# Feed-forward stage: a pipelined final token chunk (per-tile last products, roots, gain and stores, residual rows loaded into idle buffers) and re-spaced operand splitting

A Trainium2 kernel in raw Bass, reviewed for correctness before it was run.

## The reference

~~~python
import jax, jax.numpy as jnp
from jax import lax
import numpy as np
D_MODEL = 1024
BATCH = 1
SEQ = 2048
DEPTH = 1
CHUNK = 64
HEAD_DIM = 64
EPS = 1e-6
A_HEADS = 8
A_KV_HEADS = 2
A_GROUP = A_HEADS // A_KV_HEADS
WINDOW = 128
WINDOW_CHUNKS = WINDOW // CHUNK
B_HEADS = 8
Q_RANK = 256
KV_RANK = 128
IDX_HEADS = 4
IDX_DIM = 64
TOPK_MAX = 256
B_QBLOCK = 128
D_MIX = A_HEADS * HEAD_DIM + B_HEADS * HEAD_DIM
D_FF = -(-8 * D_MODEL // (3 * 256)) * 256
IN_SIZES = (A_HEADS * HEAD_DIM,
            A_KV_HEADS * HEAD_DIM,
            A_KV_HEADS * HEAD_DIM,
            Q_RANK,
            KV_RANK,
            IDX_DIM,
            IDX_HEADS)
D_IN = sum(IN_SIZES)
kernel_name = "hymba_swa_sink_dsa_alibi_sandwich_adaln"
def rms_norm(x, g):
    xf = x.astype(jnp.float32)
    y = xf * lax.rsqrt(jnp.mean(xf * xf, axis=-1, keepdims=True) + EPS)
    return (y * g.astype(jnp.float32)).astype(x.dtype)
def alibi_slopes(n):
    return 2.0 ** (-8.0 * jnp.arange(1, n + 1, dtype=jnp.float32) / n)
def sliding_window_sink_attention(q, k, v, sinks, slopes):
    B, T = q.shape[:2]
    NC = T // CHUNK
    W = WINDOW_CHUNKS
    qc = q.reshape(B, NC, CHUNK, A_KV_HEADS, A_GROUP, HEAD_DIM)
    def band(t):
        tc = t.reshape(B, NC, CHUNK, A_KV_HEADS, HEAD_DIM)
        tp = jnp.pad(tc, ((0, 0), (W - 1, 0), (0, 0), (0, 0), (0, 0)))
        return jnp.concatenate([tp[:, i:i + NC] for i in range(W)], axis=2)
    kb, vb = band(k), band(v)
    logits = jnp.einsum('bnqgrd,bnkgd->bngrqk', qc, kb).astype(jnp.float32) * (HEAD_DIM ** -0.5)
    qi = jnp.arange(CHUNK)
    kj = jnp.arange(W * CHUNK)
    dist = jnp.abs((W - 1) * CHUNK + qi[:, None] - kj[None, :]).astype(jnp.float32)
    logits = logits - slopes.reshape(A_KV_HEADS, A_GROUP)[:, :, None, None] * dist
    valid = (jnp.arange(NC)[:, None] * CHUNK + kj[None, :]) >= (W - 1) * CHUNK
    logits = jnp.where(valid[None, :, None, None, None, :], logits, -jnp.inf)
    sink = sinks.astype(jnp.float32).reshape(A_KV_HEADS, A_GROUP)[None, None, :, :, None, None]
    m = jnp.maximum(jnp.max(logits, axis=-1, keepdims=True), sink)
    p = jnp.exp(logits - m)
    denom = jnp.sum(p, axis=-1, keepdims=True) + jnp.exp(sink - m)
    probs = (p / denom).astype(v.dtype)
    out = jnp.einsum('bngrqk,bnkgd->bnqgrd', probs, vb)
    return out.reshape(B, T, A_HEADS * HEAD_DIM)
def dsa_sparse_attention(q, k, v, q_idx, k_idx, w_idx, slopes):
    B, T = q.shape[:2]
    L = T
    topk = min(TOPK_MAX, L // 4)
    nb = T // B_QBLOCK
    key_pos = jnp.arange(T)
    def to_blocks(a):
        return jnp.moveaxis(a.reshape(B, nb, B_QBLOCK, *a.shape[2:]), 1, 0)
    def block(args):
        blk, qb, qib, wb = args
        t_pos = blk * B_QBLOCK + jnp.arange(B_QBLOCK)
        chunk_end = (t_pos // CHUNK + 1) * CHUNK
        visible = key_pos[None, :] < chunk_end[:, None]
        dots = jax.nn.relu(jnp.einsum('bqhd,bsd->bqhs', qib, k_idx).astype(jnp.float32))
        score = jnp.einsum('bqh,bqhs->bqs', wb.astype(jnp.float32), dots)
        score = jnp.where(visible[None], score, -jnp.inf)
        _, idx = lax.top_k(score, topk)
        sel_valid = idx < chunk_end[None, :, None]
        kg = jax.vmap(lambda kk, ii: kk[ii])(k, idx)
        vg = jax.vmap(lambda vv, ii: vv[ii])(v, idx)
        logits = jnp.einsum('bqhd,bqkd->bhqk', qb, kg).astype(jnp.float32) * (HEAD_DIM ** -0.5)
        dist = jnp.abs(t_pos[None, :, None] - idx).astype(jnp.float32)
        logits = logits - slopes[None, :, None, None] * dist[:, None]
        logits = jnp.where(sel_valid[:, None], logits, -jnp.inf)
        probs = jax.nn.softmax(logits, axis=-1).astype(v.dtype)
        return jnp.einsum('bhqk,bqkd->bqhd', probs, vg)
    out = lax.map(block, (jnp.arange(nb), to_blocks(q), to_blocks(q_idx), to_blocks(w_idx)))
    return jnp.moveaxis(out, 0, 1).reshape(B, T, B_HEADS * HEAD_DIM)
def setup_inputs(seed: int = 0) -> dict:
    key = jax.random.key(seed)
    ks = jax.random.split(key, 20)
    f32 = jnp.float32
    def nrm(k, shape, scale):
        return jax.random.normal(k, shape, f32) * scale
    def gain(k, n):
        return 1.0 + 0.05 * jax.random.normal(k, (DEPTH, n), f32)
    return {
        "x": jax.random.normal(ks[0], (BATCH, SEQ, D_MODEL), f32),
        "c": jax.random.normal(ks[1], (BATCH, D_MODEL), f32),
        "w_ada": nrm(ks[2], (DEPTH, D_MODEL, 6 * D_MODEL), 0.5 * D_MODEL ** -0.5),
        "b_ada": nrm(ks[3], (DEPTH, 6 * D_MODEL), 0.01),
        "g_pre_mix": gain(ks[4], D_MODEL),
        "g_post_mix": gain(ks[5], D_MODEL),
        "w_in": nrm(ks[6], (DEPTH, D_MODEL, D_IN), D_MODEL ** -0.5),
        "q_norm_g": gain(ks[7], Q_RANK),
        "kv_norm_g": gain(ks[8], KV_RANK),
        "w_uq": nrm(ks[9], (DEPTH, Q_RANK, B_HEADS * HEAD_DIM), Q_RANK ** -0.5),
        "w_qidx": nrm(ks[10], (DEPTH, Q_RANK, IDX_HEADS * IDX_DIM), Q_RANK ** -0.5),
        "w_ukv": nrm(ks[11], (DEPTH, KV_RANK, 2 * HEAD_DIM), KV_RANK ** -0.5),
        "a_sinks": nrm(ks[12], (DEPTH, A_HEADS), 0.5),
        "w_o": nrm(ks[13], (DEPTH, D_MIX, D_MODEL), D_MIX ** -0.5),
        "g_pre_ffn": gain(ks[14], D_MODEL),
        "g_post_ffn": gain(ks[15], D_MODEL),
        "w_gate_up": nrm(ks[16], (DEPTH, D_MODEL, 2 * D_FF), D_MODEL ** -0.5),
        "w_down": nrm(ks[17], (DEPTH, D_FF, D_MODEL), D_FF ** -0.5),
    }
def reference(x, c, w_ada, b_ada, g_pre_mix, g_post_mix, w_in, q_norm_g, kv_norm_g,
              w_uq, w_qidx, w_ukv, a_sinks, w_o, g_pre_ffn, g_post_ffn, w_gate_up, w_down):
    B, T, _ = x.shape
    slopes_a = alibi_slopes(A_HEADS)
    slopes_b = alibi_slopes(B_HEADS)
    split_points = np.cumsum(IN_SIZES)[:-1]
    c_act = jax.nn.silu(c)
    for l in range(DEPTH):
        mod = c_act @ w_ada[l] + b_ada[l]
        sh1, sc1, gt1, sh2, sc2, gt2 = [m[:, None, :] for m in jnp.split(mod, 6, axis=-1)]
        h = rms_norm(x, g_pre_mix[l]) * (1.0 + sc1) + sh1
        proj = h @ w_in[l]
        qa, ka, va, cq, ckv, kidx, widx = jnp.split(proj, split_points, axis=-1)
        qa = qa.reshape(B, T, A_HEADS, HEAD_DIM)
        ka = ka.reshape(B, T, A_KV_HEADS, HEAD_DIM)
        va = va.reshape(B, T, A_KV_HEADS, HEAD_DIM)
        out_a = sliding_window_sink_attention(qa, ka, va, a_sinks[l], slopes_a)
        cq = rms_norm(cq, q_norm_g[l])
        qb = (cq @ w_uq[l]).reshape(B, T, B_HEADS, HEAD_DIM)
        qidx = (cq @ w_qidx[l]).reshape(B, T, IDX_HEADS, IDX_DIM)
        kvb = rms_norm(ckv, kv_norm_g[l]) @ w_ukv[l]
        kb, vb = kvb[..., :HEAD_DIM], kvb[..., HEAD_DIM:]
        widx = widx * (IDX_HEADS ** -0.5 * IDX_DIM ** -0.5)
        out_b = dsa_sparse_attention(qb, kb, vb, qidx, kidx, widx, slopes_b)
        mix = jnp.concatenate([out_a, out_b], axis=-1) @ w_o[l]
        x = x + gt1 * rms_norm(mix, g_post_mix[l])
        h2 = rms_norm(x, g_pre_ffn[l]) * (1.0 + sc2) + sh2
        gate, up = jnp.split(h2 @ w_gate_up[l], 2, axis=-1)
        f = (jax.nn.silu(gate) * up) @ w_down[l]
        x = x + gt2 * rms_norm(f, g_post_ffn[l])
    return x
_drawn_inputs = setup_inputs
def setup_inputs(seed=0):
    import zlib
    import numpy as np
    out = dict(_drawn_inputs(seed))
    spreads = {}
    factors = {'g_post_mix': 3.341,
     'kv_norm_g': 4.01,
     'a_sinks': 8.0,
     'g_pre_ffn': 3.076,
     'g_post_ffn': 3.94}
    for name, (base, spread) in spreads.items():
        noise = np.random.default_rng([zlib.crc32(name.encode()), seed]).standard_normal(out[name].shape)
        drawn = base * np.exp(spread * noise) if base else spread * noise
        out[name] = __import__('jax').numpy.asarray(drawn.astype(out[name].dtype))
    for name, factor in factors.items():
        out[name] = (out[name] * factor).astype(out[name].dtype)
    return out
~~~

## The kernel before

This version passed the check below.

Parts that the change does not touch are left out, as marked.

~~~python
from contextlib import ExitStack
import concourse.bass as bass
from concourse import mybir
F32 = mybir.dt.float32
F32R = mybir.dt.float32r
BF16 = mybir.dt.bfloat16
F16 = mybir.dt.float16
I32 = mybir.dt.int32
ALU = mybir.AluOpType
ACT = mybir.ActivationFunctionType
AX = mybir.AxisListType
P = 128
D = 1024
T = 2048
KD = D // P
CHUNK = 64
HD = 64
HEADS = 8
A_KV = 2
Q_RANK = 256
KV_RANK = 128
IDX_HEADS = 4
TOPK = 256
D_FF = 2816
KF = D_FF // P
D_IN = 1220
NB = T // P
EPS = 1e-6
SCALE = HD ** -0.5
IDX_SCALE = IDX_HEADS ** -0.5 * HD ** -0.5
BIG = 2.0 ** 100
LOWEST = -3.0e38
C_KA, C_VA, C_CQ, C_CKV, C_KI, C_WI = 512, 640, 768, 1024, 1152, 1216
BANK = 512
SLOPES = [2.0 ** (-8.0 * (h + 1) / HEADS) for h in range(HEADS)]
TOK = 512
NCHUNK = T // TOK
TPC = TOK // P
RING = 5
ROW = T - P
class Kept:
    def __init__(self, ctx, nc):
        def sb(name, shape, dt=F32):
            return ctx.enter_context(nc.sbuf_tensor(name, shape, dt))
        def sem(name):
            return ctx.enter_context(nc.semaphore(name))
# ... lines 47 to 53 left out
class OutputWeights:
    def __init__(self, ctx, nc, kept):
        self.rows = ctx.enter_context(nc.sbuf_tensor("rows_of_logits", [P, RING * ROW], F32))
        self.w_o = self.rows[:, 0:KD * D].rearrange("p (k n) -> p k n", n=D)
        self.mix0 = kept.row[:].rearrange("p (k t) -> p k t", t=P)
        self.wo_in = [ctx.enter_context(nc.semaphore("wo_in%d" % k)) for k in range(KD)]
        self.mix0_in = ctx.enter_context(nc.semaphore("mix0_in"))
class Resident:
    def __init__(self, ctx, nc, kept, later):
        def sb(name, shape):
            return ctx.enter_context(nc.sbuf_tensor(name, shape, F32))
# ... lines 65 to 75 left out
        self.weights_in = ctx.enter_context(nc.semaphore("weights_in"))
        self.w_in_loaded = ctx.enter_context(nc.semaphore("w_in_loaded"))
        self.x_loaded = ctx.enter_context(nc.semaphore("x_loaded"))
def modulation(nc, w, shared):
    with ExitStack() as ctx:
        def sb(name, shape, dt=F32):
            return ctx.enter_context(nc.sbuf_tensor(name, shape, dt))
        def sem(name):
            return ctx.enter_context(nc.semaphore(name))
        NCH = 2 * D // BANK
# ... lines 86 to 94 left out
        ps = ctx.enter_context(nc.psum_tensor("mod_ps", [P, NCH, BANK], F32))
# ... lines 96 to 105 left out
        def _(sp):
# ... lines 107 to 115 left out
            done = shared.weights_in
            sp.dma_start(shared.w_uq[:], w["w_uq"].rearrange("(k p) n -> p k n", p=P)).then_inc(done, 16)
            sp.dma_start(shared.w_qi[:], w["w_qidx"].rearrange("(k p) n -> p k n", p=P)).then_inc(done, 16)
            for i in range(2):
                sp.dma_start(shared.w_uk2[:, i * HD:(i + 1) * HD], w["w_ukv"][:, 0:HD]).then_inc(done, 16)
            sp.dma_start(shared.w_uv[:], w["w_ukv"][:, HD:]).then_inc(done, 16)
            sp.dma_start(shared.gq[:], w["q_norm_g"].partition_broadcast(P)).then_inc(done, 16)
            sp.dma_start(shared.gkv[:], w["kv_norm_g"].partition_broadcast(P)).then_inc(done, 16)
            sp.dma_start(shared.sink[:], w["a_sinks"].partition_broadcast(P)).then_inc(done, 16)
            sp.dma_start(shared.w_in[:], w["w_in"].rearrange("(k p) n -> p k n", p=P)
                         ).then_inc(shared.w_in_loaded, 16)
# ... lines 127 to 163 left out
SEARCH = [("bit", j) for j in range(32)] + [("ties", 0), ("ties", 1), ("bias", 0)]
ON_SCALAR = [("bit", j) for j in range(32)]
AFTER_SCALAR = [("above", 0), ("ties", 0), ("ties", 1), ("bias", 0)]
# ... lines 167 to 214 left out
MODS = 4
MOD_PARTS = 4
MOD_COLS = D // MOD_PARTS
MOD_GAINS = ("g_post_mix", None, "g_pre_ffn", "g_post_ffn")
# ... lines 219 to 267 left out
LAG = {"scalar": {"mod": 0, "transposes": 0, "proj": 0, "latent": 1, "latent_up": 1, "queries": 1},
       "vector": {"norm": 1, "latent": 2, "latent_up": 2, "queries": 2}}
WORK_USES = {"mod": lambda s: 1, "transposes": lambda s: 2, "proj": lambda s: (s[2] + 1) % 2, "latent": lambda s: 2,
             "latent_up": lambda s: 1, "queries": lambda s: 1,
             "scores": lambda s: IDX_HEADS}
SPLITS = {"latent": 2, "latent_up": 3, "queries": 2}
# ... lines 274 to 339 left out
def mixing(nc, w, shared):
    plan = Plan()
    with ExitStack() as ctx:
        def sb(name, shape, dt=F32):
            return ctx.enter_context(nc.sbuf_tensor(name, shape, dt))
        def psum(name, shape):
            return ctx.enter_context(nc.psum_tensor(name, shape, F32))
        def sem(name):
            return ctx.enter_context(nc.semaphore(name))
# ... lines 349 to 452 left out
        N_W = 8
        def row(i):
            k = i % RING
            if plan.heads[i][0:2] != ("B", NB - 1):
# ... lines 457 to 511 left out
        def _(pool):
            step = [0]
            def link(ins):
                step[0] += 1
                ins.then_inc(pool_step, 1)
                pool.wait_ge(pool_step, step[0])
            link(nc.gpsimd.memset(ident[:], 0.0))
            nc.gpsimd.affine_select(out=ident[:], in_=ident[:], compare_op=ALU.not_equal, fill=1.0, base=0,
# ... lines 520 to 523 left out
            for k in range(31):
                nc.gpsimd.memset(power[:, k:k + 1], 2.0 ** k).then_inc(pool_step, 1)
            step[0] += 31
            pool.wait_ge(pool_step, step[0])
            def start_pick(b):
                if b > 3:
                    pool.wait_ge(bias_ready, b - 3)
                nc.gpsimd.memset(pick[:], 0).then_inc(pick_ready, 1)
            def move_pick(b, action):
                L = P * (b + 1)
# ... lines 534 to 580 left out
            for s in plan.steps:
# ... lines 582 to 597 left out
                else:
                    done, out_ready, jobs = lat_ssq, lat_rstd, ((1, Q_RANK), (2, KV_RANK))
                pool.wait_ge(done, b + 1)
                for j, width in jobs:
                    link(nc.gpsimd.tensor_scalar(rstd[:, j:j + 1], ssq[:, j:j + 1], 1.0 / width, EPS,
# ... lines 603 to 614 left out
        def _(pe):
# ... lines 616 to 696 left out
            def scores(s):
# ... lines 698 to 701 left out
                for h in range(IDX_HEADS):
                    ps = next_work(u)
                    nc.tensor.matmul(ps[:, 0:n], qi_hi[:, h, :], ki[:, o:o + n], start=True, stop=False)
                    nc.tensor.matmul(ps[:, 0:n], qi_lo[:, h, :], ki[:, o:o + n],
                                     start=False, stop=True).then_inc(work_full, 1)
                    u += 1
            def piece(i, c):
                kind, b, h = plan.heads[i]
                g = h // (HEADS // A_KV)
                if c == 0 and h == 0:
                    last = ("latent_up", b) if kind == "A" else ("queries", "B", b)
                    pe.wait_ge(split_done, plan.split0[last] + SPLITS[last[0]])
                o, n = key_chunks(kind, b)[c]
                m = plan.chunk0[i] + c
# ... lines 716 to 807 left out
        def _(act):
# ... lines 809 to 812 left out
            def norm(s):
                b = s[1]
                act.wait_ge(x_loaded, 16 * (b + 1))
                if b:
                    act.wait_ge(lat_rstd, b)
                    act.wait_ge(work_full, plan.work0["proj", b - 1, 4] + 1)
                nc.scalar.activation(squares, x_in[:], ACT.Square, accum_out=ssq[:, 0:1]).then_inc(x_ssq, 1)
            def load_ada(r):
                c0 = 2 * D + r * D
# ... lines 822 to 839 left out
            def proj(s):
# ... lines 841 to 857 left out
                nc.scalar.activation(squares[:, 0:Q_RANK], pj[:, C_CQ:C_CQ + Q_RANK], ACT.Square,
                                     accum_out=ssq[:, 1:2]).then_inc(act_step, 1)
                act.wait_ge(act_step, b + 1)
                nc.scalar.activation(squares[:, 0:KV_RANK], pj[:, C_CKV:C_CKV + KV_RANK], ACT.Square,
                                     accum_out=ssq[:, 2:3]).then_inc(lat_ssq, 1)
                nc.scalar.activation(kk[:, 0:2, :, :],
                                     pj[:, C_KA:C_KA + P].rearrange("p (g d) -> p g d", g=2).unsqueeze(2)
# ... lines 865 to 867 left out
            def latent(s):
# ... lines 869 to 885 left out
                nc.scalar.activation(k_hi[HD:P, 0:3, :], pairs(keys[HD:P, :]), ACT.Copy)
                nc.scalar.activation(raw[HD:P, 0:3, :], pairs(keys[HD:P, :]), ACT.Copy).then_inc(raw_ready, 1)
                copy_out(latT_kv[:], ps[:, 3 * P:4 * P])
                act.wait_ge(work_full, u + 2)
                copy_out(latT[:, b % 3, 0:2, :], pairs(work[(u + 1) % 2][:, 0:2 * P]))
            def latent_up(s):
# ... lines 892 to 899 left out
                high_twice(qi_hi, pairs(ps[:, 0:2 * P]), 1.0)
                nc.scalar.activation(raw[:, 0:2, :], pairs(ps[:, 0:2 * P]), ACT.Copy).then_inc(raw_ready, 1)
                copy_out(vb[:, b, :], ps[:, 3 * P:3 * P + HD])
            def high_twice(dst, src, scale):
# ... lines 904 to 945 left out
            def copy_transposed(i, g):
# ... lines 947 to 949 left out
                o = 4 * P * g
                nc.scalar.activation(row(i)[:, o:o + n], tbank[t % 2][:, 0:n], ACT.Copy).then_inc(pt_ready, 1)
            def copy_totals(i):
                kind, b, h = plan.heads[i]
# ... lines 954 to 959 left out
            def sum_signs(b, action):
                L = P * (b + 1)
# ... lines 962 to 968 left out
            def head(i, actions=()):
# ... lines 970 to 974 left out
                for g in range(max(groups, 1)):
                    if g < groups:
                        copy_transposed(i - 2, g)
                    if g in (0, 2) and len(waiting) > 1:
                        sum_signs(*waiting.pop(0))
                    if g == min(1, max(groups, 1) - 1) and 1 <= i <= n:
# ... lines 981 to 1008 left out
        def _(dve):
            step = [0]
            def link(ins, between=None, third=3):
# ... lines 1012 to 1014 left out
                if between:
                    between(third)
                dve.wait_ge(dve_step, done)
            def norm(s):
                b = s[1]
# ... lines 1020 to 1050 left out
            def scores(s):
# ... lines 1052 to 1069 left out
                L = P * (b + 1)
# ... lines 1071 to 1083 left out
            def count_next(b, between):
                L = P * (b + 1)
# ... lines 1086 to 1091 left out
            def threshold_bit(b, j, between):
                L = P * (b + 1)
# ... lines 1094 to 1101 left out
            def ties(b, part, between):
                L = P * (b + 1)
# ... lines 1104 to 1123 left out
            def mask_bias(b):
                L = P * (b + 1)
# ... lines 1126 to 1244 left out
RAW_COUNT = raw_counts()
OUT_ORDER = [("A", 0), ("A", 1)] + [o for b in range(NB) for o in (("A", b + 2), ("B", b)) if o[1] < NB]
AFFINE_LOADS = MOD_PARTS * (1 + sum(g is not None for g in MOD_GAINS))
N_CONST = 9
def project_output(nc, w, later, ahead):
    with ExitStack() as ctx:
        def sb(name, shape, dt=F32):
            return ctx.enter_context(nc.sbuf_tensor(name, shape, dt))
        def psum(name, shape):
            return ctx.enter_context(nc.psum_tensor(name, shape, F32))
        def sem(name):
            return ctx.enter_context(nc.semaphore(name))
# ... lines 1257 to 1296 left out
        def _(sp):
# ... lines 1298 to 1306 left out
            def tile(j, s, more):
# ... lines 1308 to 1311 left out
                sp.wait_ge(x1_made, t + 1)
                sp.dma_start(w["x1"][bass.ts(t, P), :], x1[:, s]).then_inc(x1_stored[s], 16)
                if more:
                    load_x(t + 2, s)
# ... lines 1316 to 1330 left out
            for s in range(2):
                sp.wait_ge(h2T_stored[s], 16 + 16 * (TPC // 2))
            sp.dma_start(ahead.x_lo[:].bitcast(F32), h2T_dram[:, :, 0:TOK]).then_inc(ahead.x_loaded, 16)
            for s in range(2):
                sp.dma_start(ahead.raw[:, s].rearrange("p (k n) -> p k n", n=P),
                             w["w_gate_up"].rearrange("(k p) n -> p k n", p=P)[:, :, s * D_FF:s * D_FF + P]
                             ).then_inc(ahead.raw_in[s], 16)
            sp.dma_start(ahead.row[:], w["mods"][GT2:GT2 + 1, :].partition_broadcast(P)).then_inc(ahead.row_in, 16)
            for s in range(2):
                tile(NB // 2 - 1, s, False)
# ... lines 1341 to 1346 left out
        def _(pool):
            nc.gpsimd.memset(ident[:], 0.0).then_inc(pool_step, 1)
            for j, v in enumerate((-0.5, 1.0 / D, EPS)):
                nc.gpsimd.memset(cols[:, j:j + 1], v).then_inc(pool_step, 1)
            pool.wait_ge(pool_step, 4)
            nc.gpsimd.affine_select(out=ident[:], in_=ident[:], compare_op=ALU.not_equal, fill=1.0, base=0,
                                    pattern=[[-1, P]], channel_multiplier=1).then_inc(consts, 1)
            with pool.Fori(0, NB // 2) as j:
                for s in range(2):
                    for i in range(2):
                        n = 4 * j + 2 * s + i
                        pool.wait_ge(square_done, n + 1)
                        root = rstd[:, s, i:i + 1]
                        nc.gpsimd.tensor_tensor(root, ssq[:, s, i:i + 1], cols[:, 1:2], ALU.mult
                                                ).then_inc(pool_step, 1)
                        pool.wait_ge(pool_step, 2 * n + 5)
                        nc.gpsimd.tensor_tensor(root, root, cols[:, 2:3], ALU.add).then_inc(pool_step, 1)
                        pool.wait_ge(pool_step, 2 * n + 6)
                        nc.gpsimd.tensor_tensor(root, root, cols[:, 0:1], ALU.pow).then_inc(root_done, 1)
        @block.tensor
        def _(pe):
# ... lines 1368 to 1401 left out
        def _(act):
            def high(j, s, src=None):
# ... lines 1404 to 1407 left out
                nc.scalar.activation(mix_hi[:, s], mix[:, s] if src is None else src, ACT.Copy).then_inc(mix_high, 1)
            def square(i, t, s, src):
                n = 2 * t + i
                if not isinstance(n, int) or n > 0:
                    act.wait_ge(square_done, n)
                nc.scalar.activation(junk[:], src, ACT.Square, accum_out=ssq[:, s, i:i + 1]
                                     ).then_inc(square_done, 1)
            def copy_turned(n, j, s):
                act.wait_ge(turned, n + 1)
# ... lines 1417 to 1444 left out
        def _(dve):
# ... lines 1446 to 1449 left out
            def tile(j, s, more):
                t = 2 * j + s
                if more:
                    low(t + 1, 1 - s)
                dve.wait_ge(root_done, 2 * t + 1)
                if not isinstance(j, int) or j > 0:
                    dve.wait_ge(x1_stored[s], 16 * j)
# ... lines 1457 to 1460 left out
                dve.wait_ge(x_in[s], 16 * (j + 1))
                nc.vector.tensor_tensor(x1[:, s], x1[:, s], x[:, s], ALU.add).then_inc(x1_made, 1)
                dve.wait_ge(root_done, 2 * t + 2)
                nc.vector.scalar_tensor_tensor(h2[:, s], x1[:, s], rstd[:, s, 1:2], rows[:, 1, :],
                                               ALU.mult, ALU.mult).then_inc(h2_scaled, 1)
# ... lines 1466 to 1480 left out
def ffn(nc, w, ahead):
    HALF = D // 2
    UP = 2 * KF
    DOWN = KF // 2
    PANELS = UP + 2 * DOWN
    with ExitStack() as ctx:
        def sb(name, shape, dt=F32):
            return ctx.enter_context(nc.sbuf_tensor(name, shape, dt))
        def psum(name, shape):
            return ctx.enter_context(nc.psum_tensor(name, shape, F32))
        def sem(name):
            return ctx.enter_context(nc.semaphore(name))
        x_hi = sb("x_hi", [P, KD, TOK], F32R)
        x_lo, raw, row = ahead.x_lo, ahead.raw, ahead.row
        a_hi = sb("a_hi", [P, KF, TOK], F32R)
        a_lo = sb("a_lo", [P, KF, TOK], F32R)
        p_hi = sb("p_hi", [P, 2, D], F32R)
        p_lo = sb("p_lo", [P, 2, D], F32R)
        x1 = sb("x1_in", [P, 2, D])
        out = sb("out_rows", [P, 2, D])
        first_half = sb("first_half", [P, TPC, HALF])
        cols = sb("cols3", [P, 3, TPC])
        ssq = sb("ssq3", [P, 2, TPC])
        rstd = sb("rstd3", [P, TPC])
        th = sb("th", [P, 2, TOK])
        act32 = sb("act32", [P, 2, TOK])
        junk = sb("junk3", [P, HALF], BF16)
        gbank = [psum("gbank0", [P, TOK]), psum("gbank1", [P, TOK])]
        ubank = [psum("ubank0", [P, TOK]), psum("ubank1", [P, TOK])]
        dbank = [psum("dbank%d" % t, [P, HALF]) for t in range(TPC)]
        row_in, x_loaded, raw_in = ahead.row_in, ahead.x_loaded, ahead.raw_in
        x_high = sem("x_high")
        x_split = sem("x_split")
        raw_given = sem("raw_given")
        panel_used = sem("panel_used")
        panel_high = sem("panel_high")
        panel_ready = sem("panel_ready")
        tanh_done = sem("tanh_done")
        gated = sem("gated")
        act_made = sem("act_made")
        act_high = sem("act_high")
        act_ready = sem("act_ready")
        half_copied = sem("half_copied")
        square_done = sem("f_square_done")
        root_done = sem("f_root_done")
        x1_in = [sem("x1_in0"), sem("x1_in1")]
        out_scaled = sem("out_scaled")
        out_made = sem("out_made")
        out_stored = [sem("out_stored0"), sem("out_stored1")]
        pool_step = sem("f_pool_step")
        block = ctx.enter_context(nc.Block())
        def chunks(engine, chunk):
            chunk(0, True, False)
            with engine.Fori(1, NCHUNK - 1) as c:
                chunk(c, False, False)
            chunk(NCHUNK - 1, False, True)
        def used(engine, c, n):
            engine.wait_ge(panel_used, c * PANELS + n + 1)
        @block.sync
        def _(sp):
# ... lines 1541 to 1543 left out
            def panel(c, n, s, dst, src):
                if not isinstance(c * PANELS + n, int) or c * PANELS + n >= 2:
                    sp.wait_ge(raw_given, c * PANELS + n - 1)
                sp.dma_start(dst, src).then_inc(raw_in[s], 16)
            def up_pair(c, j):
                for s in range(2):
                    panel(c, 2 * j + s, s, raw[:, s].rearrange("p (k n) -> p k n", n=P),
                          wgu[:, :, bass.ds(j * P + s * D_FF, P)])
            def down_panel(c, n, s, m, half):
                panel(c, UP + n, s, raw[:, s].rearrange("p (k n) -> p k n", n=HALF),
                      wd[bass.ds(m, 1), :, :, half * HALF:(half + 1) * HALF].rearrange("a p k n -> p (a k) n"))
            def load_x(c):
                sp.dma_start(x_lo[:].bitcast(F32), h2T[:, :, bass.ts(c, TOK)]).then_inc(x_loaded, 16)
            def load_x1(c, t):
                if t < 2 and (not isinstance(c, int) or c > 0):
                    sp.wait_ge(out_made, c * TPC - 1 + t)
                sp.dma_start(x1[:, t % 2], w["x1"][bass.ds(c * TOK + t * P, P), :]).then_inc(x1_in[t % 2], 16)
            def store(c, t):
                sp.wait_ge(out_made, c * TPC + t + 1)
                sp.dma_start(w["out"][bass.ds(c * TOK + t * P, P), :], out[:, t % 2]).then_inc(out_stored[t % 2], 16)
                if t + 2 < TPC:
                    load_x1(c, t + 2)
            def chunk(c, first, last):
                for j in range(1, 3):
                    up_pair(c, j)
                    if not first:
                        store(c - 1, 2 * j - 2)
                        store(c - 1, 2 * j - 1)
                with sp.Fori(3, KF) as j:
                    up_pair(c, j)
                with sp.Fori(0, DOWN // 2) as q:
                    for s in range(2):
                        down_panel(c, q * 2 + s, s, q * 2 + s, 0)
                if not last:
                    used(sp, c, UP - 1)
                    load_x(c + 1)
                down_panel(c, DOWN - 1, 0, DOWN - 1, 0)
                down_panel(c, DOWN, 1, 0, 1)
                with sp.Fori(0, DOWN // 2) as q:
                    for s in range(2):
                        down_panel(c, q * 2 + s + DOWN + 1, s, q * 2 + s + 1, 1)
                if not last:
                    up_pair(c + 1, 0)
                for t in range(2):
                    load_x1(c, t)
            chunks(sp, chunk)
            for t in range(TPC):
                store(NCHUNK - 1, t)
            for s in range(2):
                sp.wait_ge(out_stored[s], 16 * NCHUNK * TPC // 2)
        @block.gpsimd
        def _(pool):
            for j, v in enumerate((-0.5, 1.0 / D, EPS)):
                nc.gpsimd.memset(cols[:, j, :], v).then_inc(pool_step, 1)
            pool.wait_ge(pool_step, 3)
            def roots(c):
                pool.wait_ge(square_done, (c + 1) * 2 * TPC)
                nc.gpsimd.tensor_tensor(rstd[:], ssq[:, 0, :], ssq[:, 1, :], ALU.add).then_inc(pool_step, 1)
                pool.wait_ge(pool_step, 3 * c + 4)
                nc.gpsimd.tensor_tensor(rstd[:], rstd[:], cols[:, 1, :], ALU.mult).then_inc(pool_step, 1)
                pool.wait_ge(pool_step, 3 * c + 5)
                nc.gpsimd.tensor_tensor(rstd[:], rstd[:], cols[:, 2, :], ALU.add).then_inc(pool_step, 1)
                pool.wait_ge(pool_step, 3 * c + 6)
                nc.gpsimd.tensor_tensor(rstd[:], rstd[:], cols[:, 0, :], ALU.pow).then_inc(root_done, 1)
            with pool.Fori(0, NCHUNK) as c:
                roots(c)
        @block.tensor
        def _(pe):
            def up_product(c, j, s, which, begins=False):
                n = 2 * j + which
                bank = (gbank, ubank)[which][s]
                pe.wait_ge(panel_ready, c * PANELS + n + 1)
                pe.wait_ge((gated, act_made)[which], c * KF + j + 1)
                for k in range(KD):
                    if begins and k % 2 == 0:
                        pe.wait_ge(x_split, 4 * c + k // 2 + 1)
                    wh, wl = p_hi[:, which, k * P:(k + 1) * P], p_lo[:, which, k * P:(k + 1) * P]
                    nc.tensor.matmul(bank[:], wh, x_hi[:, k, :], start=(k == 0), stop=False)
                    nc.tensor.matmul(bank[:], wh, x_lo[:, k, :], start=False, stop=False)
                    mm = nc.tensor.matmul(bank[:], wl, x_hi[:, k, :], start=False, stop=(k == KD - 1))
                mm.then_inc(panel_used, 1)
            def down_product(c, n, s, m, start, stop, refill=False):
                pe.wait_ge(panel_ready, c * PANELS + UP + n + 1)
                for i in range(2):
                    wh, wl = p_hi[:, s, i * HALF:(i + 1) * HALF], p_lo[:, s, i * HALF:(i + 1) * HALF]
                    for t in range(TPC):
                        if refill and i == 0:
                            pe.wait_ge(half_copied, c * TPC + t + 1)
                        ah = a_hi[:, m * 2 + i, t * P:(t + 1) * P]
                        al = a_lo[:, m * 2 + i, t * P:(t + 1) * P]
                        begin, end = start and i == 0, stop and i == 1
                        nc.tensor.matmul(dbank[t][:], ah, wh, start=begin, stop=False)
                        nc.tensor.matmul(dbank[t][:], ah, wl, start=False, stop=False)
                        mm = nc.tensor.matmul(dbank[t][:], al, wh, start=False, stop=end)
                mm.then_inc(panel_used, 1)
            def chunk(c, first, last):
                for s in range(2):
                    for which in range(2):
                        up_product(c, s, s, which, begins=(s == 0 and which == 0))
                with pe.Fori(1, KF // 2) as jj:
                    for s in range(2):
                        for which in range(2):
                            up_product(c, jj * 2 + s, s, which)
                pe.wait_ge(act_ready, (c + 1) * KF + 2)
                if not first:
                    pe.wait_ge(out_made, c * TPC)
                for n in range(2 * DOWN):
                    m = n % DOWN
                    down_product(c, n, n % 2, m, m == 0, m == DOWN - 1, refill=(n == DOWN))
            chunks(pe, chunk)
        @block.scalar
        def _(act):
            def panel_high_part(c, pair, s):
                act.wait_ge(raw_in[s], (c * (PANELS // 2) + pair + 1) * 16)
                if not isinstance(c * PANELS + 2 * pair, int) or c * PANELS + 2 * pair > 0:
                    act.wait_ge(panel_used, c * PANELS + 2 * pair + s - 1)
                nc.scalar.activation(p_hi[:, s], raw[:, s], ACT.Copy).then_inc(panel_high, 1)
            def x_high_part(c, part):
                k = slice(part * KD // 4, (part + 1) * KD // 4)
                act.wait_ge(x_loaded, 16 * (c + 1))
                nc.scalar.activation(x_hi[:, k, :], x_lo[:, k, :].bitcast(F32), ACT.Copy).then_inc(x_high, 1)
            def square(src, c, half, t):
                n = (c * 2 + half) * TPC + t
                if not isinstance(n, int) or n > 0:
                    act.wait_ge(square_done, n)
                nc.scalar.activation(junk[:], src, ACT.Square, accum_out=ssq[:, half, t:t + 1]
                                     ).then_inc(square_done, 1)
            def up_step(c, j, s):
                used(act, c, 2 * j)
                act.wait_ge(gated, c * KF + j + 1)
                nc.scalar.activation(th[:, s], gbank[s][:], ACT.Tanh, scale=0.5).then_inc(tanh_done, 1)
                for which in range(2):
                    panel_high_part(c, j + 1, which)
                act.wait_ge(act_made, c * KF + j + 3)
                nc.scalar.activation(a_hi[:, bass.ds(j, 1), :].rearrange("p a n -> p (a n)"), act32[:, s],
                                     ACT.Copy).then_inc(act_high, 1)
            def second_squares(c):
                used(act, c, PANELS - 1)
                for t in range(TPC):
                    square(dbank[t][:], c, 1, t)
            def chunk(c, first, last):
                if not first:
                    second_squares(c - 1)
                with act.Fori(0, KF // 2) as jj:
                    for s in range(2):
                        up_step(c, jj * 2 + s, s)
                with act.Fori(0, DOWN // 2) as q:
                    for s in range(2):
                        panel_high_part(c, q + KF + 1, s)
                used(act, c, UP + DOWN - 1)
                for t in range(TPC):
                    nc.scalar.activation(first_half[:, t, :], dbank[t][:], ACT.Copy).then_inc(half_copied, 1)
                for s in range(2):
                    panel_high_part(c, KF + DOWN // 2 + 1, s)
                if not first:
                    act.wait_ge(root_done, c)
                for t in range(TPC):
                    act.wait_ge(half_copied, c * TPC + t + 1)
                    square(first_half[:, t, :], c, 0, t)
                with act.Fori(DOWN // 2 + 2, DOWN - 1) as q:
                    for s in range(2):
                        panel_high_part(c, q + KF, s)
                if not last:
                    for part in range(4):
                        x_high_part(c + 1, part)
                for s in range(2):
                    panel_high_part(c, KF + DOWN - 1, s)
                if not last:
                    for s in range(2):
                        panel_high_part(c + 1, 0, s)
            nc.scalar.sem_inc(gated, 2)
            for part in range(4):
                x_high_part(0, part)
                if part < 2:
                    panel_high_part(0, 0, part)
            chunks(act, chunk)
            second_squares(NCHUNK - 1)
        @block.vector
        def _(dve):
            def low_part(number, s):
                dve.wait_ge(panel_high, number + 1)
                nc.vector.tensor_tensor(p_lo[:, s], raw[:, s], p_hi[:, s].bitcast(F32), ALU.subtract
                                        ).then_inc(panel_ready, 1)
                dve.wait_ge(panel_ready, number + 1)
                nc.vector.sem_inc(raw_given, 1)
            def x_low_part(c, part):
                k = slice(part * KD // 4, (part + 1) * KD // 4)
                dve.wait_ge(x_high, 4 * c + part + 1)
                nc.vector.tensor_tensor(x_lo[:, k, :], x_lo[:, k, :].bitcast(F32), x_hi[:, k, :].bitcast(F32),
                                        ALU.subtract).then_inc(x_split, 1)
            def up_step(c, j, s):
                dve.wait_ge(tanh_done, c * KF + j + 1)
                dve.wait_ge(act_ready, c * KF + j + 1)
                nc.vector.scalar_tensor_tensor(act32[:, s], th[:, s], 1.0, gbank[s][:], ALU.add, ALU.mult
                                               ).then_inc(gated, 1)
                low_part(c * PANELS + 2 * j + 2, 0)
                dve.wait_ge(gated, c * KF + j + 3)
                used(dve, c, 2 * j + 1)
                nc.vector.scalar_tensor_tensor(act32[:, s], act32[:, s], 0.5, ubank[s][:], ALU.mult, ALU.mult
                                               ).then_inc(act_made, 1)
                low_part(c * PANELS + 2 * j + 3, 1)
                dve.wait_ge(act_high, c * KF + j + 1)
                a = a_hi[:, bass.ds(j, 1), :].rearrange("p a n -> p (a n)").bitcast(F32)
                nc.vector.tensor_tensor(a_lo[:, bass.ds(j, 1), :].rearrange("p a n -> p (a n)"), act32[:, s], a,
                                        ALU.subtract).then_inc(act_ready, 1)
            def tail_tile(c, t):
                s = t % 2
                dve.wait_ge(root_done, c + 1)
                n = c * TPC + t
                if not isinstance(n, int) or n >= 2:
                    dve.wait_ge(out_stored[s], (c * (TPC // 2) + t // 2) * 16)
                for half, src in enumerate((first_half[:, t, :], dbank[t][:])):
                    at = slice(half * HALF, (half + 1) * HALF)
                    nc.vector.scalar_tensor_tensor(out[:, s, at], src, rstd[:, t:t + 1], row[:, at],
                                                   ALU.mult, ALU.mult).then_inc(out_scaled, 1)
                dve.wait_ge(out_scaled, 2 * n + 2)
                dve.wait_ge(x1_in[s], (c * (TPC // 2) + t // 2 + 1) * 16)
                nc.vector.tensor_tensor(out[:, s], out[:, s], x1[:, s], ALU.add).then_inc(out_made, 1)
            def chunk(c, first, last):
                for s in range(2):
                    if not first:
                        tail_tile(c - 1, 2 * s)
                        tail_tile(c - 1, 2 * s + 1)
                    up_step(c, s, s)
                with dve.Fori(1, KF // 2) as jj:
                    for s in range(2):
                        up_step(c, jj * 2 + s, s)
                with dve.Fori(1, DOWN - 1) as q:
                    for s in range(2):
                        low_part(c * PANELS + UP + q * 2 + s, s)
                if not last:
                    for part in range(4):
                        x_low_part(c + 1, part)
                for s in range(2):
                    low_part(c * PANELS + PANELS - 2 + s, s)
                if not last:
                    for s in range(2):
                        low_part((c + 1) * PANELS + s, s)
            nc.vector.sem_inc(act_made, 2)
            nc.vector.sem_inc(act_ready, 2)
            for part in range(4):
                x_low_part(0, part)
                if part < 2:
                    low_part(part, part)
            dve.wait_ge(row_in, 16)
            chunks(dve, chunk)
            for t in range(TPC):
                tail_tile(NCHUNK - 1, t)
_INS = ["x", "c", "w_ada", "b_ada", "g_pre_mix", "g_post_mix", "w_in", "q_norm_g", "kv_norm_g", "w_uq",
        "w_qidx", "w_ukv", "a_sinks", "w_o", "g_pre_ffn", "g_post_ffn", "w_gate_up", "w_down"]
def kernel(**inputs):
    import numpy as _np
    import concourse.bacc as _bacc
    from concourse import mybir as _mybir
    from concourse.bass_utils import run_bass_kernel_spmd as _run
    nc = _bacc.Bacc("TRN2", target_bir_lowering=False, num_devices=1)
    arrays, w = {}, {}
    for name in _INS:
        a = _np.ascontiguousarray(inputs[name])
        if a.ndim == 3:
            a = a[0]
        arrays[f"in_{name}"] = a
        w[name] = nc.dram_tensor(f"in_{name}", a.shape, _mybir.dt.from_np(a.dtype), kind="ExternalInput").ap()
    w["out"] = nc.dram_tensor("out_0", (T, D), F32, kind="ExternalOutput").ap()
    w["mods"] = nc.dram_tensor("mods", (4, D), F32).ap()
    w["mixT"] = nc.dram_tensor("mixT", (D, T), F32).ap()
    w["h2T"] = nc.dram_tensor("h2T", (D, T), F32).ap()
    w["x1"] = nc.dram_tensor("x1", (T, D), F32).ap()
    with ExitStack() as kept_ctx:
        kept = Kept(kept_ctx, nc)
        with ExitStack() as later_ctx:
            later = OutputWeights(later_ctx, nc, kept)
            with ExitStack() as ctx:
                shared = Resident(ctx, nc, kept, later)
                modulation(nc, w, shared)
# ... lines 1819 to 1824 left out
~~~

## The change

The change shortens the serial tail of the feed-forward stage. In the last chunk the final down-projection panel finishes one token tile at a time, so the squares, reciprocal root, scaling, residual add and store of each tile overlap the products of the next. The first output half is multiplied by its gain early. The residual rows of tiles 2 and 3 go into the free `raw` slots, and their results are built in `th` and `act32`, so neither of these two tiles waits for a store. In every chunk the down products also start before the last two activation blocks are split, and the splitting of the next chunk's input is spread between the last four panels.

~~~diff
--- before.py
+++ after.py
@@ -1512,8 +1512,10 @@
         x_high = sem("x_high")
         x_split = sem("x_split")
         raw_given = sem("raw_given")
         panel_used = sem("panel_used")
+        tile_done = sem("tile_done")
+        half_gained = sem("half_gained")
         panel_high = sem("panel_high")
         panel_ready = sem("panel_ready")
         tanh_done = sem("tanh_done")
         gated = sem("gated")
@@ -1585,11 +1587,19 @@
                 if not last:
                     up_pair(c + 1, 0)
                 for t in range(2):
                     load_x1(c, t)
+                if last:
+                    for t in range(2, TPC):
+                        sp.wait_ge(raw_given, c * PANELS + PANELS - TPC + t + 1)
+                        sp.dma_start(raw[:, t - 2], w["x1"][c * TOK + t * P:c * TOK + (t + 1) * P, :]
+                                     ).then_inc(x1_in[t % 2], 16)
             chunks(sp, chunk)
             for t in range(TPC):
-                store(NCHUNK - 1, t)
+                n = (NCHUNK - 1) * TPC + t
+                done = out[:, t] if t < 2 else (th, act32)[t - 2][:].rearrange("p a n -> p (a n)")
+                sp.wait_ge(out_made, n + 1)
+                sp.dma_start(w["out"][n * P:(n + 1) * P, :], done).then_inc(out_stored[t % 2], 16)
             for s in range(2):
                 sp.wait_ge(out_stored[s], 16 * NCHUNK * TPC // 2)
         @block.gpsimd
         def _(pool):
@@ -1604,10 +1614,22 @@
                 pool.wait_ge(pool_step, 3 * c + 5)
                 nc.gpsimd.tensor_tensor(rstd[:], rstd[:], cols[:, 2, :], ALU.add).then_inc(pool_step, 1)
                 pool.wait_ge(pool_step, 3 * c + 6)
                 nc.gpsimd.tensor_tensor(rstd[:], rstd[:], cols[:, 0, :], ALU.pow).then_inc(root_done, 1)
-            with pool.Fori(0, NCHUNK) as c:
+            with pool.Fori(0, NCHUNK - 1) as c:
                 roots(c)
+            for t in range(TPC):
+                c = NCHUNK - 1
+                step = 3 * c + 3 + 3 * t
+                root = rstd[:, t:t + 1]
+                pool.wait_ge(square_done, c * 2 * TPC + TPC + t + 1)
+                nc.gpsimd.tensor_tensor(root, ssq[:, 0, t:t + 1], ssq[:, 1, t:t + 1], ALU.add).then_inc(pool_step, 1)
+                pool.wait_ge(pool_step, step + 1)
+                nc.gpsimd.tensor_tensor(root, root, cols[:, 1, t:t + 1], ALU.mult).then_inc(pool_step, 1)
+                pool.wait_ge(pool_step, step + 2)
+                nc.gpsimd.tensor_tensor(root, root, cols[:, 2, t:t + 1], ALU.add).then_inc(pool_step, 1)
+                pool.wait_ge(pool_step, step + 3)
+                nc.gpsimd.tensor_tensor(root, root, cols[:, 0, t:t + 1], ALU.pow).then_inc(root_done, 1)
         @block.tensor
         def _(pe):
             def up_product(c, j, s, which, begins=False):
                 n = 2 * j + which
@@ -1635,22 +1657,38 @@
                         nc.tensor.matmul(dbank[t][:], ah, wh, start=begin, stop=False)
                         nc.tensor.matmul(dbank[t][:], ah, wl, start=False, stop=False)
                         mm = nc.tensor.matmul(dbank[t][:], al, wh, start=False, stop=end)
                 mm.then_inc(panel_used, 1)
+            def last_product(c, n, s, m):
+                pe.wait_ge(panel_ready, c * PANELS + UP + n + 1)
+                for t in range(TPC):
+                    for i in range(2):
+                        wh, wl = p_hi[:, s, i * HALF:(i + 1) * HALF], p_lo[:, s, i * HALF:(i + 1) * HALF]
+                        ah = a_hi[:, m * 2 + i, t * P:(t + 1) * P]
+                        al = a_lo[:, m * 2 + i, t * P:(t + 1) * P]
+                        nc.tensor.matmul(dbank[t][:], ah, wh, start=False, stop=False)
+                        nc.tensor.matmul(dbank[t][:], ah, wl, start=False, stop=False)
+                        mm = nc.tensor.matmul(dbank[t][:], al, wh, start=False, stop=(i == 1))
+                    mm.then_inc(tile_done, 1)
             def chunk(c, first, last):
                 for s in range(2):
                     for which in range(2):
                         up_product(c, s, s, which, begins=(s == 0 and which == 0))
                 with pe.Fori(1, KF // 2) as jj:
                     for s in range(2):
                         for which in range(2):
                             up_product(c, jj * 2 + s, s, which)
-                pe.wait_ge(act_ready, (c + 1) * KF + 2)
+                pe.wait_ge(act_ready, (c + 1) * KF)
                 if not first:
                     pe.wait_ge(out_made, c * TPC)
                 for n in range(2 * DOWN):
                     m = n % DOWN
-                    down_product(c, n, n % 2, m, m == 0, m == DOWN - 1, refill=(n == DOWN))
+                    if n == DOWN - 1:
+                        pe.wait_ge(act_ready, (c + 1) * KF + 2)
+                    if last and n == 2 * DOWN - 1:
+                        last_product(c, n, n % 2, m)
+                    else:
+                        down_product(c, n, n % 2, m, m == 0, m == DOWN - 1, refill=(n == DOWN))
             chunks(pe, chunk)
         @block.scalar
         def _(act):
             def panel_high_part(c, pair, s):
@@ -1699,16 +1737,16 @@
                     act.wait_ge(root_done, c)
                 for t in range(TPC):
                     act.wait_ge(half_copied, c * TPC + t + 1)
                     square(first_half[:, t, :], c, 0, t)
-                with act.Fori(DOWN // 2 + 2, DOWN - 1) as q:
+                with act.Fori(DOWN // 2 + 2, DOWN - 2) as q:
                     for s in range(2):
                         panel_high_part(c, q + KF, s)
-                if not last:
-                    for part in range(4):
-                        x_high_part(c + 1, part)
-                for s in range(2):
-                    panel_high_part(c, KF + DOWN - 1, s)
+                for q in range(DOWN - 2, DOWN):
+                    for s in range(2):
+                        if not last:
+                            x_high_part(c + 1, 2 * (q - DOWN + 2) + s)
+                        panel_high_part(c, KF + q, s)
                 if not last:
                     for s in range(2):
                         panel_high_part(c + 1, 0, s)
             nc.scalar.sem_inc(gated, 2)
@@ -1716,9 +1754,11 @@
                 x_high_part(0, part)
                 if part < 2:
                     panel_high_part(0, 0, part)
             chunks(act, chunk)
-            second_squares(NCHUNK - 1)
+            for t in range(TPC):
+                act.wait_ge(tile_done, t + 1)
+                square(dbank[t][:], NCHUNK - 1, 1, t)
         @block.vector
         def _(dve):
             def low_part(number, s):
                 dve.wait_ge(panel_high, number + 1)
@@ -1758,8 +1798,28 @@
                                                    ALU.mult, ALU.mult).then_inc(out_scaled, 1)
                 dve.wait_ge(out_scaled, 2 * n + 2)
                 dve.wait_ge(x1_in[s], (c * (TPC // 2) + t // 2 + 1) * 16)
                 nc.vector.tensor_tensor(out[:, s], out[:, s], x1[:, s], ALU.add).then_inc(out_made, 1)
+            def gain_half():
+                dve.wait_ge(square_done, (NCHUNK - 1) * 2 * TPC + TPC)
+                for t in range(TPC):
+                    nc.vector.tensor_tensor(first_half[:, t, :], first_half[:, t, :], row[:, 0:HALF], ALU.mult
+                                            ).then_inc(half_gained, 1)
+            def last_tile(t):
+                c = NCHUNK - 1
+                to = out[:, t] if t < 2 else (th, act32)[t - 2][:].rearrange("p a n -> p (a n)")
+                x = x1[:, t] if t < 2 else raw[:, t - 2]
+                dve.wait_ge(root_done, c + t + 1)
+                if t < 2:
+                    dve.wait_ge(out_stored[t], c * (TPC // 2) * 16)
+                dve.wait_ge(x1_in[t % 2], (c * (TPC // 2) + t // 2 + 1) * 16)
+                dve.wait_ge(half_gained, t + 1)
+                nc.vector.scalar_tensor_tensor(to[:, HALF:], dbank[t][:], rstd[:, t:t + 1], row[:, HALF:],
+                                               ALU.mult, ALU.mult).then_inc(out_scaled, 1)
+                nc.vector.scalar_tensor_tensor(to[:, 0:HALF], first_half[:, t, :], rstd[:, t:t + 1], x[:, 0:HALF],
+                                               ALU.mult, ALU.add).then_inc(out_scaled, 1)
+                dve.wait_ge(out_scaled, 2 * (c * TPC + t) + 1)
+                nc.vector.tensor_tensor(to[:, HALF:], to[:, HALF:], x[:, HALF:], ALU.add).then_inc(out_made, 1)
             def chunk(c, first, last):
                 for s in range(2):
                     if not first:
                         tail_tile(c - 1, 2 * s)
@@ -1767,16 +1827,16 @@
                     up_step(c, s, s)
                 with dve.Fori(1, KF // 2) as jj:
                     for s in range(2):
                         up_step(c, jj * 2 + s, s)
-                with dve.Fori(1, DOWN - 1) as q:
+                with dve.Fori(1, DOWN - 2) as q:
                     for s in range(2):
                         low_part(c * PANELS + UP + q * 2 + s, s)
-                if not last:
-                    for part in range(4):
-                        x_low_part(c + 1, part)
-                for s in range(2):
-                    low_part(c * PANELS + PANELS - 2 + s, s)
+                for q in range(DOWN - 2, DOWN):
+                    for s in range(2):
+                        if not last:
+                            x_low_part(c + 1, 2 * (q - DOWN + 2) + s)
+                        low_part(c * PANELS + UP + q * 2 + s, s)
                 if not last:
                     for s in range(2):
                         low_part((c + 1) * PANELS + s, s)
             nc.vector.sem_inc(act_made, 2)
@@ -1786,10 +1846,11 @@
                 if part < 2:
                     low_part(part, part)
             dve.wait_ge(row_in, 16)
             chunks(dve, chunk)
+            gain_half()
             for t in range(TPC):
-                tail_tile(NCHUNK - 1, t)
+                last_tile(t)
 _INS = ["x", "c", "w_ada", "b_ada", "g_pre_mix", "g_post_mix", "w_in", "q_norm_g", "kv_norm_g", "w_uq",
         "w_qidx", "w_ukv", "a_sinks", "w_o", "g_pre_ffn", "g_post_ffn", "w_gate_up", "w_down"]
 def kernel(**inputs):
     import numpy as _np
~~~

## The check

The check is the build for the chip, then a run in the instruction-level simulator with its race detector on. The run must end, and the outputs must be finite and agree with the reference within bounds. The ways it can end:

A. it passes
B. a data race: two accesses to the same memory (SBUF, PSUM or DRAM) that nothing orders, a PSUM bank conflict among them
C. a semaphore race: a wait that different increments can meet, or an increment or clear that is not ordered with a wait and can change what the wait sees
D. deadlock or hang: instructions wait on each other for ever, whether the build finds the cycle, the simulator stops, or the run times out
E. NaN or inf turns up in an output or on the way
F. wrong values: finite, but they differ from the reference by more than the check allows
G. a read of memory that was never written or still holds another tile's data, or an access out of bounds
H. the build refuses the kernel: no space, an operand or instruction that the hardware rules do not allow, or a check of the builder such as low-precision accumulation
I. the chip stops the program with an error

## The review, before the run

Constants: KF = 22, UP = 44, DOWN = 11, PANELS = 66, TPC = 4, NCHUNK = 4, so the last chunk has c = 3.

**Early start of the down products.** `act_ready` begins at 2, so `(c + 1) * KF` means block j = 19 is split. Panels m = 0..9 read blocks 0..19. The wait for `+ 2` stands before n = 10, which reads blocks 20 and 21. The up banks and `dbank` are separate PSUM banks. Safe.

**Re-spaced splitting.** The scalar loop covers pairs 29 and 30, then q = 9, 10 gives panels 62..65, with input parts 0..3 placed before them. The vector loop covers panels 46..61, then uses the same order. `load_x` is issued after `used(sp, c, UP - 1)` and before panel 54, so no cycle forms and `x_hi` and `x_lo` are free. Safe.

**Last product.** Each tile accumulates into its own `dbank[t]`, and `tile_done` reaches 4. The missing final `panel_used` increment has no waiter left. The vector engine reads `dbank[t]` only after `root_done`, hence after the scalar square of that bank. Safe.

**Roots.** `pool_step` is 12 after three chunks, and `step = 3 * c + 3 + 3 * t` starts at 12. `square_done` waits are 29..32, and `root_done` reaches 4..7, matching `c + t + 1`. The earlier readers of `rstd` finished before `out_made` reached 12, which the tensor engine waited for. Safe.

**Gain in place.** `gain_half` waits for 28 squares, so every scalar read of `first_half` has ended. `half_gained` covers the later read. The algebra is unchanged. Safe.

**Reused buffers.**
- `raw[:, 0]` is overwritten after `raw_given` 263 and `raw[:, 1]` after 264, which are exactly the low parts of panels 64 and 65. The scalar reads precede these through `panel_high`.
- `th` and `act32` have no reader left after block 21 is split. Both flatten to 1024 columns.
- `out[:, 0:2]` waits for 96 on each `out_stored`, which is six earlier stores.
- The final add waits for `2 * n + 1`, which covers the half it reads. The other half is an earlier instruction on the same in-order engine. Safe.

**Stores.** Two last stores may share `out_stored[s]` in flight, but the only later wait is for the full total of 128. Safe.

**Residual loads: the least trusted place.** `load_x1(c, 0)` raises `x1_in[0]` from 96 to 112. The next increment on it is the new `sp.dma_start(raw[:, t - 2], ...).then_inc(x1_in[t % 2], 16)` with t = 2, which takes it to 128. Between the two, SP waits only for `raw_given`. That proves panel 64 was consumed and says nothing about the first load.

The only wait on `x1_in[0]` in this chunk is the vector engine's, in `last_tile`, and SP does not follow it. Both transfers can therefore be in flight, and the wait for 112 can be met by part of one and part of the other. The same holds for `x1_in[1]` with tiles 1 and 3.

The Trainium skill's "DMA: Bandwidth & Descriptors" page says that a transfer's engines post their increments independently. It says that completion is not first-in-first-out per issuing engine, and that two transfers in flight need separate semaphores. Sharing the SP queue is no ordering.

The earlier version kept one load in flight per semaphore. Tile 2's load followed `store(c, 0)`, whose `out_made` wait came after the vector engine had waited on `x1_in`. The change removes that link. Several panel steps probably let the first load land in time, so finite, correct values are likely, yet no line orders the pair. Separate semaphores for tiles 2 and 3 would close it.

Chances: A 27%, B 5%, C 60%, D 3%, E 1%, F 1%, G 1%, H 2%, I 0%.

Forecast: C.

## The result

The version failed with a semaphore race.

~~~text
SemaphoreRace: DVE (I-22054) waits for semaphore $206 x1_in0 >= 112, which can be met by SP (I-18131) (incremented it to 112) and also by SP (I-18135) (incremented it to 128): on hardware the wait may pass after either.
~~~

## The repair

A later version passed the same check. Against the failing version:

~~~diff
--- before.py
+++ after.py
@@ -1509,18 +1509,19 @@
         ubank = [psum("ubank0", [P, TOK]), psum("ubank1", [P, TOK])]
         dbank = [psum("dbank%d" % t, [P, HALF]) for t in range(TPC)]
         row_in, x_loaded, raw_in = ahead.row_in, ahead.x_loaded, ahead.raw_in
         x_high = sem("x_high")
         x_split = sem("x_split")
         raw_given = sem("raw_given")
         panel_used = sem("panel_used")
         tile_done = sem("tile_done")
         half_gained = sem("half_gained")
+        x1_late = [sem("x1_late0"), sem("x1_late1")]
         panel_high = sem("panel_high")
         panel_ready = sem("panel_ready")
         tanh_done = sem("tanh_done")
         gated = sem("gated")
         act_made = sem("act_made")
         act_high = sem("act_high")
         act_ready = sem("act_ready")
         half_copied = sem("half_copied")
         square_done = sem("f_square_done")
@@ -1586,19 +1587,19 @@
                         down_panel(c, q * 2 + s + DOWN + 1, s, q * 2 + s + 1, 1)
                 if not last:
                     up_pair(c + 1, 0)
                 for t in range(2):
                     load_x1(c, t)
                 if last:
                     for t in range(2, TPC):
                         sp.wait_ge(raw_given, c * PANELS + PANELS - TPC + t + 1)
                         sp.dma_start(raw[:, t - 2], w["x1"][c * TOK + t * P:c * TOK + (t + 1) * P, :]
-                                     ).then_inc(x1_in[t % 2], 16)
+                                     ).then_inc(x1_late[t - 2], 16)
             chunks(sp, chunk)
             for t in range(TPC):
                 n = (NCHUNK - 1) * TPC + t
                 done = out[:, t] if t < 2 else (th, act32)[t - 2][:].rearrange("p a n -> p (a n)")
                 sp.wait_ge(out_made, n + 1)
                 sp.dma_start(w["out"][n * P:(n + 1) * P, :], done).then_inc(out_stored[t % 2], 16)
             for s in range(2):
                 sp.wait_ge(out_stored[s], 16 * NCHUNK * TPC // 2)
         @block.gpsimd
@@ -1805,19 +1806,22 @@
                     nc.vector.tensor_tensor(first_half[:, t, :], first_half[:, t, :], row[:, 0:HALF], ALU.mult
                                             ).then_inc(half_gained, 1)
             def last_tile(t):
                 c = NCHUNK - 1
                 to = out[:, t] if t < 2 else (th, act32)[t - 2][:].rearrange("p a n -> p (a n)")
                 x = x1[:, t] if t < 2 else raw[:, t - 2]
                 dve.wait_ge(root_done, c + t + 1)
                 if t < 2:
                     dve.wait_ge(out_stored[t], c * (TPC // 2) * 16)
-                dve.wait_ge(x1_in[t % 2], (c * (TPC // 2) + t // 2 + 1) * 16)
+                if t < 2:
+                    dve.wait_ge(x1_in[t], (c * (TPC // 2) + 1) * 16)
+                else:
+                    dve.wait_ge(x1_late[t - 2], 16)
                 dve.wait_ge(half_gained, t + 1)
                 nc.vector.scalar_tensor_tensor(to[:, HALF:], dbank[t][:], rstd[:, t:t + 1], row[:, HALF:],
                                                ALU.mult, ALU.mult).then_inc(out_scaled, 1)
                 nc.vector.scalar_tensor_tensor(to[:, 0:HALF], first_half[:, t, :], rstd[:, t:t + 1], x[:, 0:HALF],
                                                ALU.mult, ALU.add).then_inc(out_scaled, 1)
                 dve.wait_ge(out_scaled, 2 * (c * TPC + t) + 1)
                 nc.vector.tensor_tensor(to[:, HALF:], to[:, HALF:], x[:, HALF:], ALU.add).then_inc(out_made, 1)
             def chunk(c, first, last):
                 for s in range(2):
~~~

## Which parts matter

Each of these was run through the same check:

- only the part of the repair at lines 1518 to 1518 (from `panel_high = sem("panel_high")`) of the failing version: failed with a semaphore race, as before
- the repair without its part at lines 1595 to 1595 (from `).then_inc(x1_in[t % 2], 16)`) of the failing version: failed with a semaphore race, as before
- the repair without its part at lines 1814 to 1814 (from `dve.wait_ge(x1_in[t % 2], (c * (TPC // 2) + t // 2 + 1) * 16)`) of the failing version: deadlocked ("DeadlockException: Deadlock detected! / simulate(): machine quiescent with 5 timeline(s) still parked — deadlock: /   core 0 I-18143: parked on SemWait { wait: SyncWait { sync_type: semaphore, id: 211, ant_name: Some("out_made"), wait_mode: sem_ge_imm, wait_value: Some(15), wait_reg: None }, receive_overhead_ns: 0 }")

## Why

**The fault.** In the last chunk two residual loads increment the same semaphore and nothing orders their completions. The earlier one is `load_x1(c, 0)`, which increments `x1_in[0]`. The later one is the added transfer into `raw[:, 0]`, with `).then_inc(x1_in[t % 2], 16)` at t = 2.

**The counts.** Each of chunks 0 to 2 loads tiles 0 and 2 through `x1_in[0]`, so it stands at 6 × 16 = 96. In chunk c = 3, `load_x1(3, 0)` takes it to 112 and the added transfer takes it to 128. The vector engine's `last_tile(0)` waits for `(3 * 2 + 0 + 1) * 16` = 112. No other wait on this semaphore has that value, so this is the wait in the message, and the two loads are its two SP increments.

**Why nothing orders them.** The vector engine reaches `last_tile(0)` only after `chunks` and `gain_half`. Between the two transfers, SP waits for `out_made` ≥ 12 in `load_x1(3, 1)`, which it had already waited for in `store(2, 3)`, and for `raw_given` ≥ 198 + 66 − 4 + 2 + 1 = 263. That value comes from a low part inside `chunk`, ahead of the vector wait in program order. It shows that `raw[:, 0]` is free and says nothing about the load into `x1[:, 0]`. Both loads may be in flight, so the wait for 112 may be met by a mixture.

In the version before, each further load on a semaphore followed an `out_made` wait, in `load_x1` itself or in `store`. The vector engine raises `out_made` only after its own `x1_in` wait for that slot. The change bypasses this chain for tiles 2 and 3.

Tiles 1 and 3 share `x1_in[1]` in the same way. The message names only `x1_in0`, so that second pair is a reading of the code.

**The repair.** It has three parts, and the runs show how they depend on each other.
- The declaration of `x1_late` alone failed as before, since nothing uses it.
- With the transfers still on `x1_in[t % 2]` (the part at 1595 left out), the race remained. The part at 1595 is therefore what removes the second increment from the first wait.
- With the vector waits left unchanged (the part at 1814 left out), the run deadlocked. On the vector engine, `last_tile(2)` waits for `x1_in[0]` ≥ 128 ahead of its `out_made` increment, and the semaphore stays at 112. On SP, the final store loop waits for `n + 1` = 15 at t = 2, ahead of that tile's store. SP therefore waits for the vector engine, and the vector engine waits for an increment that now goes elsewhere. The message prints only the `out_made` wait of 15; the vector side is counted from the code.

For t < 2 the new wait still comes to 112. Each `x1_late` semaphore has one transfer and one wait for 16, so the repair gives real ordering and does not merely silence the check. The split roots, `last_product`, the early gain and the re-spaced splitting are unchanged in the passing version and have no part in the fault.

**Not settled.** The output holds one report and no values, so it does not show whether a simulated value would have been wrong. An SP wait for `x1_in[t % 2]` ≥ 112 before each late transfer might also serve, without new semaphores (not run).

## On a chip

It could do harm. The Trainium skill's "DMA: Bandwidth & Descriptors" page says that a transfer's engines post their increments independently, and reports stale reads on trn2 when two transfers in flight shared a semaphore. Here the wait for 112 could pass with part of `x1[:, 0]` still holding an earlier tile's rows, giving finite wrong outputs, though the first load has a head start and no run shows how often that would happen.

## The review in hindsight

The forecast was right, and the review named the two increments, the wait and the repair. The deciding step was to list what SP waits for between the two loads: "Between the two, SP waits only for `raw_given`." It then asked whether that wait followed the first load's completion, and compared it with the `out_made` chain in the version before.

That list left out one wait: `load_x1(3, 1)` stands between the two and waits for `out_made` ≥ 12, which SP had already waited for in `store(2, 3)`, so the conclusion holds. The remark "Several panel steps probably let the first load land in time" concerns values, not order. SP issues `load_x1(3, 0)` after panel 65's load, and the vector engine reads `x1[:, 0]` after panel 65 has been split and its products for tile 0 are done. The gap between the two loads is shorter: panel 65's load follows `raw_given` ≥ 262 and the late transfer follows 263, a single low part later. For tiles 1 and 3 it is two. Neither gap orders the pair.

## What to carry to other kernels

When a change issues a DMA earlier, or moves it to an idle buffer, find the wait that used to hold it back. That wait may have been protecting a shared completion semaphore as well as the buffer. For each total on a DMA semaphore that some wait names, check that the next increment is issued only after a wait for that total has passed; a free destination or a common issuing queue does not provide that. When transfers move to a new semaphore, move the matching waits too, since doing one without the other left the race or caused a deadlock here.
